# A change to a kernel

A Trainium2 kernel in raw Bass. Each change is traced through the code before it is run; then its result is given, and at the end why.

## The inputs

From the reference program:

~~~python
D_MODEL = 1024
BATCH = 1
SEQ = 256
DEPTH = 2
HYENA_WIDTH = D_MODEL // 2
HYENA_ORDER = 2
SHORT_CONV = 3
FILTER_EMB = 33
FILTER_HIDDEN = 64
HYENA_TARGET = 1e-2
FAST_DECAY_PCT = 0.3
SLOW_DECAY_PCT = 1.5
N_DIFF_HEADS = 4
DIFF_HEAD_DIM = 64
DIFF_V_DIM = 2 * DIFF_HEAD_DIM
QK_WIDTH = N_DIFF_HEADS * 2 * DIFF_HEAD_DIM
ATTN_WIDTH = N_DIFF_HEADS * DIFF_V_DIM
ROPE_THETA = 10000.0
Q_BLOCK = 128
N_BRANCHES = 2
IN_WIDTH = 3 * HYENA_WIDTH + 2 * QK_WIDTH + ATTN_WIDTH + N_BRANCHES * D_MODEL
D_FF = 2752
N_EXPERTS = 8
TOP_K = 2
MOE_BLOCK = 128
N_DENSE = (DEPTH + 1) // 2
N_MOE = DEPTH // 2
RMS_EPS = 1e-6
kernel_name = "hybrid_hyena_diffattn_moe_encoder"
F32 = jnp.float32
~~~

The reference program's inputs, by name, type and shape:

~~~text
x: float32 [1, 256, 1024]
norm_mix: float32 [2, 1024]
w_in: float32 [2, 1024, 5120]
conv_w: float32 [2, 3, 1536]
w_f1: float32 [2, 33, 64]
b_f1: float32 [2, 64]
freq1: float32 [2, 64]
w_f2: float32 [2, 64, 64]
b_f2: float32 [2, 64]
freq2: float32 [2, 64]
w_f3: float32 [2, 64, 2048]
hy_bias: float32 [2, 2, 512]
q_norm: float32 [2, 64]
k_norm: float32 [2, 64]
lam_q1: float32 [2, 64]
lam_k1: float32 [2, 64]
lam_q2: float32 [2, 64]
lam_k2: float32 [2, 64]
subln_g: float32 [2, 128]
w_hy_o: float32 [2, 512, 1024]
w_at_o: float32 [2, 512, 1024]
w_out: float32 [2, 1024, 1024]
norm_ffn: float32 [2, 1024]
w_dense_gate: float32 [1, 1024, 2752]
w_dense_up: float32 [1, 1024, 2752]
w_dense_down: float32 [1, 2752, 1024]
w_router: float32 [1, 1024, 8]
w_moe_gate: float32 [1, 8, 1024, 2752]
w_moe_up: float32 [1, 8, 1024, 2752]
w_moe_down: float32 [1, 8, 2752, 1024]
~~~

## The kernel

This version passes the check below. Parts that the changes do not touch are left out, as marked.

~~~python
from contextlib import ExitStack
import numpy as np
import concourse.bass as bass
from concourse import mybir
ALU = mybir.AluOpType
ACT = mybir.ActivationFunctionType
AX_X = mybir.AxisListType.X
F32 = mybir.dt.float32
F32R = mybir.dt.float32r
I32 = mybir.dt.int32
P = 128
D = 1024
T = 256
TB = T // P
DEPTH = 2
HW = D // 2
KD = D // P
NH, DH, DV = 4, 64, 128
FE, FH = 33, 64
FF = 2752
NE, TOPK = 8, 2
EPS = 1e-6
SLAB = 2048
RAW_SLOTS, SPLIT_SLOTS = 6, 3
CHUNK = 256
NCH = FF // CHUNK
TAIL = FF - NCH * CHUNK
MIX_SLABS = 28
FFN_SLABS = 36
CAP = 96
XTRA = (T * TOPK) // (CAP + 1)
NBLK = NE + XTRA
SLOT_ROWS = -(-(NBLK + 2) * CAP // P) * P
FIRST = {("mix", 0): 0, ("ffn", 0): MIX_SLABS, ("mix", 1): MIX_SLABS + FFN_SLABS,
         ("ffn", 1): 2 * MIX_SLABS + FFN_SLABS}
STAGES = [("mix", 0), ("ffn", 0), ("mix", 1), ("ffn", 1)]
LENGTH = {"mix": MIX_SLABS, "ffn": FFN_SLABS}
def raw_place(stage, p):
    return p + (RAW_SLOTS - MIX_SLABS % RAW_SLOTS if stage[0] == "mix" else 0)
def raw_slot(stage, p):
    return raw_place(stage, p) % RAW_SLOTS
def width_of(stage, p):
    return 4 * CHUNK if stage[0] == "ffn" and p < 4 else SLAB
FFN_WIDTHS = [4 * CHUNK] * 4 + [SLAB] * 27 + [8 * TAIL] * 2 + [SLAB, D]
SLAB_AT = [P * sum(FFN_WIDTHS[:p]) for p in range(FFN_SLABS)] + [3 * FF * D]
def uses_before(stage):
    total = [0] * RAW_SLOTS
    for s in STAGES[:STAGES.index(stage)]:
        for p in range(LENGTH[s[0]]):
            total[raw_slot(s, p)] += 1
    return total
def raw_value(stage, p):
    before = sum(raw_slot(stage, q) == raw_slot(stage, p) for q in range(p))
    return 16 * (uses_before(stage)[raw_slot(stage, p)] + before + 1)
def back(stage, p):
    every = [(s, q) for s in STAGES[:3] + [("ffn", 1)] for q in range(LENGTH[s[0]])]
    n = every.index((stage, p))
    return next((b for b in range(1, n + 1) if raw_slot(*every[n - b]) == raw_slot(stage, p)), None)
CHUNKS = ["v", "x1", "q", "x2", "k", "av", "g0", "g1", "g2", "g3"]
COLUMN = {"x1": 0, "x2": 512, "v": 1024, "q": 1536, "k": 2048, "av": 2560,
          "g0": 3072, "g1": 3584, "g2": 4096, "g3": 4608}
PLAN = [("hf0", [0, 1, 2, 3]), ("ht", [4, 5, 6, 7]), ("ft0", [0, 1, 2, 3]),
# ... lines 63 to 71 left out
PLAN_MOE = [("rt", [0, 1]), ("pos", [1])]
NEXT_HIDDEN = {"mT": ("n1", [4]), "wo1": ("n2", [6])}
def plan(layer):
    steps = [("f1", [0]), ("f2", [1])] if layer == 0 else []
    for step in PLAN:
        if layer + 1 < DEPTH and step[0] in NEXT_HIDDEN:
            steps.append(NEXT_HIDDEN[step[0]])
        steps.append(step)
    return steps + (PLAN_MOE if layer == 1 else [])
BANKS = dict(plan(0) + plan(1))
LAST_SLAB = {}
# ... lines 83 to 85 left out
def turns(counted):
    count, out = [0] * 8, {}
    for layer in range(DEPTH):
        for step, banks in plan(layer):
            for b in banks:
                count[b] += int(counted(step))
                out[layer, step, b] = count[b]
    return out
FILLS = turns(lambda step: step not in LAST_SLAB)
DRAINS = turns(lambda step: 1)
ROUND = 12582912.0
TWO_PI = (6.28125, 0.0019350051879882812, 3.019916050561733e-07)
PI_BELOW = 3.1415925
Q_FIRST = [0, NCH + 1]
LAMBDA_INIT = [0.8 - 0.6 * float(np.exp(-0.3 * layer)) for layer in range(DEPTH)]
PAR_CONV, PAR_GM, PAR_GF, PAR_QN, PAR_KN, PAR_SUB = 0, 36, 44, 52, 116, 180
PAR_N = PAR_SUB + DV
MOEC_TRI, MOEC_ONES, MOEC_TRIL, MOEC_E, MOEC_BASE, MOEC_BACK = 0, P, 2 * P, 2 * P + 64, 2 * P + 72, 2 * P + 80
MOEC_IOTA = 2 * P + 88
MOEC_N = MOEC_IOTA + CAP
def trunk(nc, x_in, slabs, par_d, lamv_d, wf1_d, wf2_d, bf_d, wf3_d, hyb_d, nffn_d, wr_d,
          cst_d, dft_d, decay_d, zt_d, moec_d, slot_h, slot_y, out):
    ctx = ExitStack()
    def sb(name, shape, dt=F32):
        return ctx.enter_context(nc.sbuf_tensor(name, shape, dt))
    def region(name, floats, variants):
        found = {}
        for variant in variants:
            inner = ExitStack()
            for n, shape, dt in variant:
                found[n] = inner.enter_context(nc.sbuf_tensor(n, shape, dt))
            assert sum(int(np.prod(s[1:])) for _, s, _ in variant) <= floats, name
            inner.close()
        sb(name, [P, floats])
        return found
    semaphores = {}
    def sem(name):
        if name not in semaphores:
            semaphores[name] = ctx.enter_context(nc.semaphore(name))
        return semaphores[name]
    RAW = sb("raw", [P, RAW_SLOTS, SLAB])
    HI = sb("w_hi", [P, SPLIT_SLOTS, SLAB], F32R)
    LO = sb("w_lo", [P, SPLIT_SLOTS, SLAB], F32R)
    X = sb("x", [P, TB, D])
    HTH = sb("hT_hi", [P, KD, T], F32R)
    HTL = sb("hT_lo", [P, KD, T], F32R)
    TMP = sb("tmp", [P, 1024])
    IDENT = sb("ident", [P, P])
    ROPE = sb("rope", [P, 2, TB, 32])
    PAR = sb("par", [P, PAR_N])
    STAT = sb("stat", [P, 96])
    LAM = sb("lam", [P, 8])
    HALF = sb("minus_half", [P, 16])
    DIAG = TMP[:, 256:512].rearrange("p (t q) -> p t q", t=TB)
    SQUARES = sb("squares", [P, DV])
    R = {}
# ... lines 142 to 169 left out
    FSP = sb("filters", [P, 2, 2, 2, 512])
    HG = FSP[:, 0].rearrange("p a b c -> p a (b c)")
    DFT = sb("dft", [P, 2, 2, TB, P])
    X_SQUARED, UPAD, QT, KT = R["x_squared"], R["upad"], R["qT"], R["kT"]
    CONV, YS = R["conv"], R["ys"]
    XV, QKV, GATES = R["xv"], R["qkv"], R["gates"]
    PS = [ctx.enter_context(nc.psum_tensor(f"bank{b}", [P, 512], F32)) for b in range(8)]
# ... lines 177 to 181 left out
    turned, act_hi_ready, act_lo_ready = sem("act_turned"), sem("act_hi_ready"), sem("act_lo_ready")
    tok_loaded, tok_turned = sem("tok_loaded"), sem("tok_turned")
    g_hi_ready, g_lo_ready = sem("g_hi_ready"), sem("g_lo_ready")
    y_taken, y_free = sem("y_taken"), sem("y_free")
    class Steps:
        def __init__(self, eng, name):
            self.eng, self.own, self.count, self.last = eng, sem(name), 0, None
        def do(self, ins, signal=None, value=None):
            if signal is None:
                self.count += 1
                signal, value = self.own, self.count
            ins.then_inc(signal, 1)
            self.last = (signal, value)
        def settle(self):
            if self.last is not None:
                self.eng.wait_ge(*self.last)
    def event(name, layer):
        return sem(f"{name}_{layer}")
    def wait_filled(eng, layer, step, i):
        b = BANKS[step][i]
        if step in LAST_SLAB:
            eng.wait_ge(slab_used, FIRST["mix", layer] + LAST_SLAB[step] + 1)
        else:
            eng.wait_ge(filled[b], FILLS[layer, step, b])
    def bank(step, i):
        return PS[BANKS[step][i]]
    def gate_up_banks(layer):
        return (lambda tb, parity: PS[2 * parity + tb]) if layer == 0 else (lambda tb, parity: PS[parity])
    def turn_bank(layer, parity):
        return PS[2 * parity] if layer == 0 else PS[2]
    def drain_of(layer, step, i):
        b = BANKS[step][i]
        return drained[b], DRAINS[layer, step, b]
    def wait_drained(eng, layer, step, i):
        eng.wait_ge(*drain_of(layer, step, i))
    S_MAX, S_NEG, S_SUM, S_FAC = (STAT[:, 64 + 4 * i:68 + 4 * i] for i in range(4))
    def router(dve, v, tt, ts, stt):
        vec = nc.vector
        lg, cmp, cmp2, rank = R["lg"], R["cmp"], R["cmp2"], R["rank"]
        sel1, sel2, sel, tv, place, far = (R[k] for k in ("sel1", "sel2", "sel", "tv", "place", "far"))
        cnt, over, jump, nbf, chosen = (R[k] for k in ("cnt", "over", "jump", "nbf", "chosen"))
        tril = R["moec"][:, MOEC_TRIL:MOEC_TRIL + 64].rearrange("p (a b) -> p a b", a=NE)
        base, back_row = (R["moec"][:, at:at + NE] for at in (MOEC_BASE, MOEC_BACK))
        iota = R["moec"][:, MOEC_IOTA:MOEC_IOTA + CAP]
        def flat(ap):
            return ap.rearrange("p a b -> p (a b)")
        def per_token(ap):
            return ap.unsqueeze(1).broadcast_to([P, TB, NE])
        def reduce(dst, src, signal=None, value=None):
            v.do(vec.tensor_reduce(dst, src, AX_X, ALU.add), signal, value)
        v.do(vec.memset(nbf[:, :], 0.0))
        for tb in range(TB):
            wait_filled(dve, 1, "rt", tb)
            reduce(lg[:, tb, :], bank("rt", tb)[:, 0:2 * NE].rearrange("p (a e) -> p e a", a=2), *drain_of(1, "rt", tb))
        for tb in range(TB):
# ... lines 237 to 239 left out
        tt(cmp[:, :, :, :], other, own, ALU.is_gt)
        tt(cmp2[:, :, :, :], other, own, ALU.is_equal)
        v.settle()
        for tb in range(TB):
# ... lines 244 to 248 left out
        v.settle()
        ts(sel1[:, :, :], rank[:, :, :], 0.0, None, ALU.is_equal)
        ts(sel2[:, :, :], rank[:, :, :], 1.0, None, ALU.is_equal)
        v.settle()
        tt(sel[:, :, :], sel1[:, :, :], sel2[:, :, :], ALU.add, sem("sel_ready"), 1)
        tt(cmp[:, :, 0, :], sel1[:, :, :], lg[:, :, :], ALU.mult)
        tt(cmp[:, :, 1, :], sel2[:, :, :], lg[:, :, :], ALU.mult)
        v.settle()
        reduce(tv[:, 0, :], cmp[:, :, 0, :])
        reduce(tv[:, 1, :], cmp[:, :, 1, :])
        v.settle()
        tt(tv[:, 2, :], tv[:, 1, :], tv[:, 0, :], ALU.subtract)
        v.settle()
        tt(tv[:, 2, :], tv[:, 2, :], STAT[:, 4:4 + TB], ALU.mult, sem("top_diff"), 1)
        for tb in range(TB):
            stt(HG[:, tb, :], X[:, tb, :], STAT[:, 4 + tb:5 + tb], R["g_row"][:, :], ALU.mult, ALU.mult,
                sem("h_scaled"), tb + 1)
        wait_filled(dve, 1, "pos", 0)
        counted = bank("pos", 0)[:, 0:TB * NE].rearrange("p (t e) -> p t e", t=TB)
        stt(R["place0"][:, :], counted[:, :, 0], 1.0, sel[:, :, 0].bitcast(F32), ALU.add, ALU.mult)
        total = bank("pos", 0)[:, TB * NE:(TB + 1) * NE]
        ts(over[:, :], total, float(CAP), None, ALU.is_gt)
        v.settle()
        for tb in range(TB):
            ts(R["psel"][:, tb, :], iota, R["place0"][:, tb:tb + 1], None, ALU.is_equal, None, sem("psel_ready"), tb + 1)
        stt(over[:, :], total, float(2 * CAP), over[:, :], ALU.is_gt, ALU.add, *drain_of(1, "pos", 0))
        v.settle()
        reduce(nbf[:, 0:1], over[:, :])
        tt(place[:, :, :], counted, per_token(base), ALU.add)
        ts(far[:, :, :], counted, float(CAP), None, ALU.is_ge)
        v.settle()
        ts(nbf[:, 0:1], nbf[:, 0:1], float(NE), None, ALU.add)
        tt(cmp[:, 0, :, :], over[:, :].unsqueeze(1).broadcast_to([P, NE, NE]), tril, ALU.mult)
        v.settle()
        v.do(vec.tensor_copy(R["nbi"][:, :], nbf[:, :]), sem("blocks_known"), 1)
        reduce(cnt[:, :], cmp[:, 0, :, :])
        v.settle()
        stt(jump[:, :], cnt[:, :], float(CAP), back_row, ALU.mult, ALU.add)
        v.settle()
        tt(far[:, :, :], far[:, :, :], per_token(jump[:, :]), ALU.mult)
# ... lines 289 to 295 left out
        v.settle()
        v.do(vec.tensor_copy(R["rowi"][:, :, :], R["rowf"][:, :, :]), sem("rows_known"), 1)
    def router_rest(dve, v, tt, ts, stt):
        vec = nc.vector
        tv, cnt, over, oh, prod, nbf = (R[k] for k in ("tv", "cnt", "over", "oh", "prod", "nbf"))
        erow = R["moec"][:, MOEC_E:MOEC_E + NE]
        tt(R["end"][:, :], cnt[:, :], over[:, :], ALU.add)
        v.settle()
        for j in range(XTRA):
            ts(R["within"][:, j, :], R["end"][:, :], float(j), None, ALU.is_gt)
        v.settle()
        for j in range(XTRA):
            stt(oh[:, j, :], cnt[:, :], float(j), R["within"][:, j, :], ALU.is_le, ALU.mult)
        v.settle()
        tt(prod[:, 0:XTRA, :], oh[:, 0:XTRA, :], erow.unsqueeze(1).broadcast_to([P, XTRA, NE]), ALU.mult)
        v.settle()
        v.do(vec.tensor_reduce(nbf[:, NE:NBLK], prod[:, 0:XTRA, :], AX_X, ALU.add))
        v.settle()
        v.do(vec.tensor_copy(R["nbe"][:, :], nbf[:, :]), sem("experts_known"), 1)
        dve.wait_ge(sem("top_exp"), 1)
        ts(tv[:, 4, :], tv[:, 3, :], 1.0, None, ALU.add)
        v.settle()
        v.do(vec.reciprocal(tv[:, 5, :], tv[:, 4, :]))
        v.settle()
        tt(tv[:, 6, :], tv[:, 3, :], tv[:, 5, :], ALU.mult)
    def load_hidden(eng, layer):
        for dst, src in ((R["zT"][:, :], zt_d), (R["wf1"][:, :], wf1_d[layer]), (R["bf"][:, :], bf_d[layer]),
                         (R["wf2"][:, :], wf2_d[layer])):
            eng.dma_start(dst, src).then_inc(event("hidden_loaded", layer), 16)
    def load_parameters(eng, layer):
        for dst, src in ((R["lamv"][:, :, :].rearrange("p a b -> p (a b)"),
                          lamv_d[layer:layer + 1, :].to_broadcast([P, 4 * DH])),
                         (R["wf3"][:, :], wf3_d[layer]),
                         (R["decay"][:, :, :, :].rearrange("p a b c -> p (a b c)"), decay_d),
                         (R["hyb"][:, :], hyb_d[layer:layer + 1, :]),
                         (PAR[:, :], par_d[layer])):
            eng.dma_start(dst, src).then_inc(event("par_loaded", layer), 16)
    block = ctx.enter_context(nc.Block())
    @block.sync
    def _(sp):
        def put(slot, dst, src, free):
            if free is not None:
                sp.wait_ge(lo_ready, free)
            sp.dma_start(dst, src).then_inc(raw_loaded[slot], 16)
# ... lines 340 to 346 left out
        for layer in range(DEPTH):
# ... lines 348 to 355 left out
            def slab(e, p, n, at, width, rows=P):
                slot = p % RAW_SLOTS
                put(slot, RAW[0:rows, slot, 0:width],
                    blocks[e, at].rearrange("o (p n) -> p (o n)", p=rows), n - RAW_SLOTS + 1)
            def block_slabs(n0, e, b=None):
                for p in range(4):
                    slab(e, p, n0 + p, slice(p * P * 4 * CHUNK, (p + 1) * P * 4 * CHUNK), 4 * CHUNK)
                with sp.Fori(0, 4) as i:
                    for j in range(6):
                        at = sp.snap(SLAB_AT[4 + j] + 6 * P * SLAB * i)
                        slab(e, 4 + j, sp.snap(n0 + 6 * i) + 4 + j, bass.ds(at, P * SLAB), SLAB)
                if b is not None:
                    sp.wait_ge(sem("slots_filled"), 16 * TOPK * TB)
                    sp.wait_ge(tok_turned, 2 * b + 2)
                    sp.dma_start(R["tok"][0:CAP, :], slot_h[bass.ds(sp.snap(CAP * b + 2 * CAP), CAP), :])\
                        .then_inc(tok_loaded, 16)
                    sp.wait_ge(y_taken, 2 * b + 2)
                    sp.dma_start(slot_y[bass.ds(sp.snap(CAP * b), CAP), :], R["y"][0:CAP, :]).then_inc(y_free, 16)
                for p in range(28, FFN_SLABS):
                    rows = TAIL - P if p == FFN_SLABS - 1 else P
                    slab(e, p, n0 + p, slice(SLAB_AT[p], SLAB_AT[p + 1]), (SLAB_AT[p + 1] - SLAB_AT[p]) // rows, rows)
            if layer == 0:
                block_slabs(first, slice(0, 1))
# ... lines 379 to 390 left out
        sp.wait_ge(y_taken, 2 * nb + 2)
        sp.dma_start(slot_y[bass.ds(sp.snap(CAP * nb), CAP), :], R["y"][0:CAP, :]).then_inc(sem("last_y_stored"), 16)
        out_rows = out.rearrange("(p t) d -> p t d", t=TB)
        for tb in range(TB):
# ... lines 395 to 398 left out
    def _(pool):
        g = Steps(pool, "pool_steps")
        def rstd(layer, name, src, dst, n, width):
            pool.wait_ge(event(f"{name}_ss", layer), 1)
            if width == D:
                g.do(nc.gpsimd.tensor_tensor(dst, src, STAT[:, TB:2 * TB], ALU.add))
                g.settle()
                src = dst
            g.do(nc.gpsimd.tensor_scalar(dst, src, 1.0 / width, EPS, ALU.mult, ALU.add))
            g.settle()
            s = event(f"{name}_rstd", layer)
            g.do(nc.gpsimd.tensor_tensor(dst, dst, HALF[:, 0:n], ALU.pow), s, 1)
        g.do(nc.gpsimd.memset(HALF[:, :], -0.5))
        g.settle()
        for layer in range(DEPTH):
# ... lines 414 to 429 left out
            if layer == 1:
                wait_filled(pool, layer, "yaT", 1)
                pool.dma_start(R["g_row"][:, :], nffn_d.to_broadcast([P, D])).then_inc(sem("moe_loaded"), 16)
                pool.dma_start(R["wr"][:, :, :], wr_d.rearrange("(k p) e -> p k e", p=P)).then_inc(sem("moe_loaded"), 16)
                pool.dma_start(R["moec"][:, :], moec_d).then_inc(sem("moe_loaded"), 16)
# ... lines 435 to 437 left out
        pool.wait_ge(y_free, 32)
        pool.wait_ge(sem("h_scaled"), TB)
        pool.wait_ge(sem("rows_known"), 1)
        for k in range(TOPK):
# ... lines 442 to 445 left out
        for tb in range(TB):
# ... lines 447 to 451 left out
    def _(act):
        a = Steps(act, "act_steps")
        done = [0]
        def copy(dst, src, signal=None, value=None, **kw):
            a.do(nc.scalar.activation(dst, src, ACT.Copy, **kw), signal, value)
        def split(n, slot_value, raw_slot, split_slot, width=SLAB):
            act.wait_ge(raw_loaded[raw_slot], slot_value)
            if not isinstance(n, int) or n >= SPLIT_SLOTS:
                act.wait_ge(slab_used, n - (SPLIT_SLOTS - 1))
            nc.scalar.activation(HI[:, split_slot, 0:width], RAW[:, raw_slot, 0:width], ACT.Copy)\
              .then_inc(hi_ready, 1)
        def split_to(last, stage):
            first = FIRST[stage]
            while done[0] <= min(last, first + LENGTH[stage[0]] - 1):
                n = done[0]
                p = n - first
                split(n, raw_value(stage, p), raw_slot(stage, p), n % SPLIT_SLOTS, width_of(stage, p))
                done[0] += 1
        for layer in range(DEPTH):
            stage = ("mix", layer)
            first = FIRST[stage]
            def ahead(step):
                split_to(first + LAST_SLAB[step] + 2, stage)
            def evac(step, i, dst, src=None, **kw):
                wait_filled(act, layer, step, i)
                copy(dst, bank(step, i)[:, :] if src is None else src, *drain_of(layer, step, i), **kw)
            def squares(i, name):
                tb, half = i // 2, i % 2
                cols = slice(half * 512, (half + 1) * 512)
                a.do(nc.scalar.activation(X_SQUARED[:, tb, cols], X[:, tb, cols], ACT.Square,
                                          accum_out=STAT[:, TB * half + tb:TB * half + tb + 1]),
                     *((event(f"{name}_ss", layer), 1) if i == 3 else (None, None)))
            def sine(which, j):
                act.wait_ge(event("sin_arg", which), j + 1)
                a.do(nc.scalar.activation(R["hdn"][:, j, :], R["rnd"][:, :], ACT.Sin),
                     event("sin_done", which), j + 1)
# ... lines 488 to 580 left out
            def turned_h(i):
                wait_filled(act, layer, "fht", i)
                for j in range(2):
                    kd = 2 * i + j
                    copy(HTH[:, kd, :], bank("fht", i)[:, j * T:(j + 1) * T], event("fht_hi", layer), kd + 1,
                         scale=PAR[:, PAR_GF + kd:PAR_GF + kd + 1])
# ... lines 587 to 610 left out
            def ffn_split(p, n0, r0, width=SLAB):
                split(n0 + p, 16 * (uses[p % RAW_SLOTS] + p // RAW_SLOTS + 1) + r0, p % RAW_SLOTS,
                      (first + p) % SPLIT_SLOTS, width)
            tbs, rows = (TB, P) if layer == 0 else (1, CAP)
            gate_up_bank = gate_up_banks(layer)
            def silu(q, n, parity, width=CHUNK):
                act.wait_ge(slab_used, n + 1)
                if not isinstance(q, int) or q:
                    act.wait_ge(act_done, q)
                for tb in range(tbs):
                    src = gate_up_bank(tb, parity)[0:rows, 0:width]
                    scale = STAT[:, 4 + tb:5 + tb] if layer == 0 else 1.0
                    ins = nc.scalar.activation(R["silu"][0:rows, tb, 0:width], src, ACT.Silu, scale=scale)
                ins.then_inc(silu_done, 1)
            def turned_hi(q, parity):
                act.wait_ge(turned, q + 1)
                nc.scalar.activation(R["act_hi"][:, :, 0:tbs * rows], turn_bank(layer, parity)[:, 0:2 * tbs * rows].rearrange("p (k t) -> p k t", k=2),
                                     ACT.Copy).then_inc(act_hi_ready, 1)
            def clear(table):
                act.dma_start(table.rearrange("(b p) d -> p b d", p=P),
                              X_SQUARED[:, 0, :].unsqueeze(1).broadcast_to([P, SLOT_ROWS // P, D])).then_inc(y_free, 16)
            def turned_tokens_hi(b):
                for i in range(2):
                    act.wait_ge(tok_turned, 2 * b + i + 1)
                    nc.scalar.activation(HTH[:, 4 * i:4 * i + 4, 0:CAP],
                                         PS[6 + i][:, 0:4 * CAP].rearrange("p (k t) -> p k t", k=4), ACT.Copy)\
                        .then_inc(g_hi_ready, 1)
            def take_y(b):
                act.wait_ge(slab_used, FFN_SLABS * b + first)
                act.wait_ge(y_free, 16 * b + 32)
                nc.scalar.activation(R["y"][0:CAP, 0:512], PS[4][0:CAP, :], ACT.Copy).then_inc(y_taken, 1)
            def ffn_block(b, is_moe):
                n0 = act.snap(FFN_SLABS * b + first) if is_moe else first
                r0 = act.snap(16 * (FFN_SLABS // RAW_SLOTS) * b) if is_moe else 0
                qb = act.snap((NCH + 1) * b + Q_FIRST[layer]) if is_moe else Q_FIRST[layer]
                if is_moe:
                    ffn_split(2, n0, r0, 4 * CHUNK)
                ffn_split(3, n0, r0, 4 * CHUNK)
                if is_moe:
                    take_y(b)
                ffn_split(4, n0, r0)
                ffn_split(5, n0, r0)
                silu(qb, n0 + 3, 0)
                ffn_split(6, n0, r0)
                def chunk(p, q, parity, n0, r0, width=SLAB):
                    turned_hi(q - 1, 1 - parity)
                    ffn_split(p + 3, n0, r0, width)
                    silu(q, n0 + p + 1, parity)
                    ffn_split(p + 4, n0, r0, width)
                    ffn_split(p + 5, n0, r0, width)
                if not is_moe:
                    act.wait_ge(sem("zeros_ready"), 1)
                    clear(slot_h)
                with act.Fori(0, 4) as i:
                    n0i, r0i = act.snap(n0 + 6 * i), act.snap(r0 + 16 * i)
                    qi = act.snap(qb + 2 * i)
                    chunk(4, qi + 1, 1, n0i, r0i)
                    chunk(7, qi + 2, 0, n0i, r0i)
                if not is_moe:
                    clear(slot_y)
                turned_hi(qb + NCH - 2, 0)
                ffn_split(31, n0, r0, 8 * TAIL)
                silu(qb + NCH - 1, n0 + 29, 1)
                ffn_split(32, n0, r0, 8 * TAIL)
                ffn_split(33, n0, r0)
                turned_hi(qb + NCH - 1, 1)
                ffn_split(34, n0, r0, D)
                silu(qb + NCH, n0 + 32, 0, TAIL)
                ffn_split(35, n0, r0, D)
                turned_hi(qb + NCH, 0)
                if is_moe:
                    ffn_split(FFN_SLABS, n0, r0, 4 * CHUNK)
                    turned_tokens_hi(b + 1)
                    ffn_split(FFN_SLABS + 1, n0, r0, 4 * CHUNK)
            if layer == 0:
                act.wait_ge(event("norm_ffn_rstd", 0), 1)
                ffn_block(0, False)
                done[0] = FIRST["mix", 1]
            else:
                turned_tokens_hi(0)
                act.wait_ge(sem("blocks_known"), 1)
                nb = act.value_load(R["nbi"][0:1, 0:1], min_val=NE, max_val=NBLK)
                with act.Fori(0, nb) as b:
                    ffn_block(b, True)
                take_y(nb)
    @block.vector
    def _(dve):
        v = Steps(dve, "dve_steps")
        vec = nc.vector
        done = [0]
        def tt(dst, in0, in1, op, signal=None, value=None):
            v.do(vec.tensor_tensor(dst, in0, in1, op), signal, value)
        def ts(dst, in0, s1, s2, op0, op1=None, signal=None, value=None):
            v.do(vec.tensor_scalar(dst, in0, s1, s2, op0, *([op1] if op1 else [])), signal, value)
        def stt(dst, in0, s, in1, op0, op1, signal=None, value=None):
            v.do(vec.scalar_tensor_tensor(out=dst, in0=in0, scalar=s, in1=in1, op0=op0, op1=op1), signal, value)
        def split(n, raw_slot, split_slot, width=SLAB):
            dve.wait_ge(hi_ready, n + 1)
            vec.tensor_tensor(LO[:, split_slot, 0:width], RAW[:, raw_slot, 0:width],
                              HI[:, split_slot, 0:width].bitcast(F32), ALU.subtract).then_inc(lo_ready, 1)
        def split_to(last, stage):
            first = FIRST[stage]
            while done[0] <= min(last, first + LENGTH[stage[0]] - 1):
                n = done[0]
                split(n, raw_slot(stage, n - first), n % SPLIT_SLOTS, width_of(stage, n - first))
                done[0] += 1
        def flat(ap):
            return ap.rearrange("p a b -> p (a b)")
        for layer in range(DEPTH):
            stage = ("mix", layer)
            first = FIRST[stage]
            def sine_arg(which, step, j):
                dve.wait_ge(event("hidden_loaded", which), 4 * 16)
                wait_filled(dve, layer, step, 0)
                arg, rnd = R["arg"][:, :], R["rnd"][:, :]
                ts(arg, bank(step, 0)[0:FH, 0:T], R["bf"][:, 2 * j:2 * j + 1], R["bf"][:, 2 * j + 1:2 * j + 2],
                   ALU.add, ALU.mult, *drain_of(layer, step, 0))
                v.settle()
                ts(rnd, arg, float(np.float32(0.5 / np.pi)), ROUND, ALU.mult, ALU.add)
                v.settle()
                ts(rnd, rnd, ROUND, None, ALU.subtract)
                for part in TWO_PI:
                    v.settle()
                    stt(arg, rnd, -part, arg, ALU.mult, ALU.add)
                v.settle()
                ts(rnd, arg, PI_BELOW, -PI_BELOW, ALU.min, ALU.max, event("sin_arg", which), j + 1)
# ... lines 737 to 747 left out
            def diagonal(name, ready):
                dve.wait_ge(event(f"{name}_rstd", layer), 1)
                for tb in range(TB):
                    ts(DIAG[:, tb, :], IDENT[:, :], STAT[:, 4 + tb:5 + tb], None, ALU.mult, None,
                       event(ready, layer), tb + 1)
# ... lines 753 to 756 left out
            def turned_h(i):
                dve.wait_ge(event("fht_hi", layer), 2 * i + 2)
                for j in range(2):
                    kd = 2 * i + j
                    stt(HTL[:, kd, :], bank("fht", i)[:, j * T:(j + 1) * T], PAR[:, PAR_GF + kd:PAR_GF + kd + 1],
                        HTH[:, kd, :].bitcast(F32), ALU.mult, ALU.subtract,
                        *(drain_of(layer, "fht", i) if j else (None, None)))
# ... lines 764 to 792 left out
            def butterflies(step, low, high):
                for ri in range(2):
                    wait_drained(dve, layer, step, 2 * ri + 1)
                    even = bank(step, 2 * ri)[:, :]
                    tt(low[:, ri, :], even, high[:, ri, :], ALU.add)
                    v.settle()
                    tt(high[:, ri, :], *((high[:, ri, :], even) if ri else (even, high[:, ri, :])), ALU.subtract,
                       *drain_of(layer, step, 2 * ri))
            t0, t1 = TMP[:, 0:512], TMP[:, 512:1024]
            def multiply_spectra(o, kt):
                re, im = YS[:, kt, 0, :], YS[:, kt, 1, :]
                v.settle()
                tt(t0, FSP[:, kt, o, 1, :], im, ALU.mult)
                tt(t1, FSP[:, kt, o, 1, :], re, ALU.mult)
                v.settle()
                tt(re, FSP[:, kt, o, 0, :], re, ALU.mult)
                tt(im, FSP[:, kt, o, 0, :], im, ALU.mult)
                v.settle()
                tt(re, re, t0, ALU.subtract)
                tt(im, im, t1, ALU.add)
            def even_odd_spectra(o):
                v.settle()
                tt(t0, YS[:, 0, 0, :], YS[:, 1, 0, :], ALU.subtract)
                tt(t1, YS[:, 0, 1, :], YS[:, 1, 1, :], ALU.subtract)
                v.settle()
                tt(YS[:, 0, 0, :], YS[:, 0, 0, :], YS[:, 1, 0, :], ALU.add)
                tt(YS[:, 0, 1, :], YS[:, 0, 1, :], YS[:, 1, 1, :], ALU.add, event("ys_ready", layer), o + 1)
            for step, _ in PLAN:
# ... lines 821 to 961 left out
                elif step[:2] == "wo":
                    if step == "wo1":
                        turned_h(0)
                        turned_h(1)
                        if layer == 1:
                            dve.wait_ge(sem("wr_hi_ready"), 1)
                            tt(R["wr_parts"][:, :, 1, :], R["wr"][:, :, :], R["wr_parts"][:, :, 0, :].bitcast(F32), ALU.subtract,
                               sem("wr_lo_ready"), 1)
                        split_to(FIRST["ffn", layer] + 1, ("ffn", layer))
# ... lines 971 to 982 left out
            if layer == 1:
                dve.wait_ge(sem("moe_loaded"), 48)
            tbs, rows = (TB, P) if layer == 0 else (1, CAP)
            gate_up_bank = gate_up_banks(layer)
            def mult(q, parity, width=CHUNK):
                dve.wait_ge(silu_done, q + 1)
                for tb in range(tbs):
                    up = gate_up_bank(tb, parity)[0:rows, width:2 * width]
                    silu, to = R["silu"][0:rows, tb, 0:width], R["act"][0:rows, tb, 0:width]
                    if layer == 0:
                        ins = vec.scalar_tensor_tensor(out=to, in0=up, scalar=STAT[:, 4 + tb:5 + tb], in1=silu,
                                                       op0=ALU.mult, op1=ALU.mult)
                    else:
                        ins = vec.tensor_tensor(to, silu, up, ALU.mult)
                ins.then_inc(act_done, 1)
            def turned_lo(q, parity):
                dve.wait_ge(act_hi_ready, q + 1)
                vec.tensor_tensor(R["act_lo"][:, :, 0:tbs * rows],
                                  turn_bank(layer, parity)[:, 0:2 * tbs * rows].rearrange("p (k t) -> p k t", k=2),
                                  R["act_hi"][:, :, 0:tbs * rows].bitcast(F32), ALU.subtract).then_inc(act_lo_ready, 1)
            def turned_tokens_lo(b):
                for i in range(2):
                    dve.wait_ge(g_hi_ready, 2 * b + i + 1)
                    vec.tensor_tensor(HTL[:, 4 * i:4 * i + 4, 0:CAP],
                                      PS[6 + i][:, 0:4 * CAP].rearrange("p (k t) -> p k t", k=4),
                                      HTH[:, 4 * i:4 * i + 4, 0:CAP].bitcast(F32), ALU.subtract).then_inc(g_lo_ready, 1)
            def take_y(b):
                dve.wait_ge(slab_used, FFN_SLABS * b + first)
                dve.wait_ge(y_free, 16 * b + 32)
                vec.tensor_copy(R["y"][0:CAP, 512:1024], PS[5][0:CAP, :]).then_inc(y_taken, 1)
            def ffn_split(p, n0, width=SLAB):
                split(n0 + p, p % FFN_SLABS % RAW_SLOTS, (first + p) % SPLIT_SLOTS, width)
            def ffn_block(b, is_moe):
                n0 = dve.snap(FFN_SLABS * b + first) if is_moe else first
                qb = dve.snap((NCH + 1) * b + Q_FIRST[layer]) if is_moe else Q_FIRST[layer]
                if is_moe:
                    ffn_split(2, n0, 4 * CHUNK)
                ffn_split(3, n0, 4 * CHUNK)
                if is_moe:
                    take_y(b)
                ffn_split(4, n0)
                mult(qb, 0)
                ffn_split(5, n0)
                ffn_split(6, n0)
                def chunk(p, q, parity, n0):
                    turned_lo(q - 1, 1 - parity)
                    ffn_split(p + 3, n0)
                    mult(q, parity)
                    ffn_split(p + 4, n0)
                    ffn_split(p + 5, n0)
                with dve.Fori(0, 4) as i:
                    n0i, qi = dve.snap(n0 + 6 * i), dve.snap(qb + 2 * i)
                    chunk(4, qi + 1, 1, n0i)
                    chunk(7, qi + 2, 0, n0i)
                turned_lo(qb + NCH - 2, 0)
                ffn_split(31, n0, 8 * TAIL)
                mult(qb + NCH - 1, 1)
                ffn_split(32, n0, 8 * TAIL)
                ffn_split(33, n0)
                turned_lo(qb + NCH - 1, 1)
                ffn_split(34, n0, D)
                mult(qb + NCH, 0, TAIL)
                ffn_split(35, n0, D)
                turned_lo(qb + NCH, 0)
                if is_moe:
                    ffn_split(FFN_SLABS, n0, 4 * CHUNK)
                    turned_tokens_lo(b + 1)
                    ffn_split(FFN_SLABS + 1, n0, 4 * CHUNK)
            if layer == 0:
                ffn_block(0, False)
                dve.wait_ge(slab_used, first + FFN_SLABS)
                for i in range(4):
                    tb, half = i // 2, slice((i % 2) * 512, (i % 2) * 512 + 512)
                    tt(X[:, tb, half], X[:, tb, half], PS[4 + i][:, :], ALU.add,
                       event("ffn_added", 0), i + 1)
                done[0] = FIRST["mix", 1]
            else:
                router(dve, v, tt, ts, stt)
                turned_tokens_lo(0)
                router_rest(dve, v, tt, ts, stt)
                nb = dve.value_load(R["nbi"][0:1, 0:1], min_val=NE, max_val=NBLK)
                with dve.Fori(0, nb) as b:
                    ffn_block(b, True)
                take_y(nb)
                for tb in range(TB):
                    for k in range(TOPK):
                        dve.wait_ge(sem(f"got{k}_{tb}"), 16)
                        v.settle()
                        stt(X[:, tb, :], R["got"][:, k, tb, :], R["tv"][:, 5 + k, tb:tb + 1], X[:, tb, :],
                            ALU.mult, ALU.add, *((sem("combined"), tb + 1) if k else (None, None)))
    @block.tensor
    def _(pe):
        mm = nc.tensor.matmul
        def hi_terms(out_, left, right, start):
            mm(out_, left[0], right[0], start=start, stop=False)
            mm(out_, left[1], right[1], start=False, stop=False)
        def bank_free(layer, step, i):
            b = BANKS[step][i]
            if DRAINS[layer, step, b] > 1:
                pe.wait_ge(drained[b], DRAINS[layer, step, b] - 1)
        def fill(layer, step, i, ins):
            ins.then_inc(filled[BANKS[step][i]], 1)
        def turn(dst, src):
            return nc.tensor.transpose(dst, src, IDENT[:, :])
        def w_parts(n_mod, lo, hi):
            return HI[:, n_mod, lo:hi], LO[:, n_mod, lo:hi]
        def project(layer, step, n, k0, nk, start, stop, turned_w, turned_by=None):
            s = n % SPLIT_SLOTS
            pe.wait_ge(hi_ready, n + 1)
            for k in range(nk):
# ... lines 1093 to 1095 left out
                if turned_w:
                    for m in range(4):
                        w_hi, _ = w_parts(s, k * 512 + m * P, k * 512 + (m + 1) * P)
                        hi_terms(bank(step, m)[:, 0:T], (w_hi, w_hi), (HTH[:, kd, :], HTL[:, kd, :]), start and k == 0)
                else:
                    w_hi, _ = w_parts(s, k * 512, (k + 1) * 512)
                    for tb in range(TB):
                        tok = slice(tb * P, (tb + 1) * P)
                        hi_terms(bank(step, tb)[:, :], (HTH[:, kd, tok], HTL[:, kd, tok]), (w_hi, w_hi), start and k == 0)
            pe.wait_ge(lo_ready, n + 1)
            for k in range(nk):
# ... lines 1107 to 1118 left out
        def hold_clock(n):
            for _ in range(n):
                mm(PS[4][:, 0:2 * P], DFT[:, 0, 0, 0, :], DFT[:, 0, 1, :, :].rearrange("p a b -> p (a b)"), start=True, stop=True)
        def turn_h(layer, i):
            for tb in range(TB):
                wait_drained(pe, layer, f"wo{i // 2}", tb)
            bank_free(layer, "fht", i)
            for j in range(4):
                kd, tb = 2 * i + j // 2, j % 2
                ins = turn(bank("fht", i)[:, j * P:(j + 1) * P], X[:, tb, kd * P:(kd + 1) * P])
            fill(layer, "fht", i, ins)
        for layer in range(DEPTH):
# ... lines 1131 to 1290 left out
            def gate_up(n, s, k0, nk, width, q, parity, turned_by=None):
                pe.wait_ge(hi_ready, n + 1)
                for k in range(nk):
# ... lines 1294 to 1297 left out
                    for tb in range(tbs):
                        tok = slice(tb * rows, (tb + 1) * rows)
                        hi_terms(gate_up_bank(tb, parity)[0:rows, 0:2 * width],
                                 (HTH[:, kd, tok], HTL[:, kd, tok]), (w_hi, w_hi), kd == 0)
                pe.wait_ge(lo_ready, n + 1)
                for k in range(nk):
                    kd = k0 + k
                    _, w_lo = w_parts(s, k * 2 * width, (k + 1) * 2 * width)
                    for tb in range(tbs):
                        tok = slice(tb * rows, (tb + 1) * rows)
                        ins = mm(gate_up_bank(tb, parity)[0:rows, 0:2 * width], HTH[:, kd, tok], w_lo,
                                 start=False, stop=kd == KD - 1)
                ins.then_inc(slab_used, 1)
            def turn_act(q, parity, width=CHUNK):
                pe.wait_ge(act_done, q + 1)
                for k in range(2):
                    h = min(P, width - k * P)
                    for tb in range(tbs):
                        at = (k * tbs + tb) * rows
                        ins = nc.tensor.transpose(turn_bank(layer, parity)[0:h, at:at + rows], R["act"][0:rows, tb, k * P:k * P + h],
                                                  IDENT[0:rows, 0:rows])
                ins.then_inc(turned, 1)
            def down(n, s, q, start, stop=False, tiles=((0, P), (1, P))):
                def term(left, right, first=False, last=False):
                    for j, (k, h) in enumerate(tiles):
                        for tb in range(tbs):
                            tok = slice(tb * rows, (tb + 1) * rows)
                            for half in range(2):
                                at = j * D + half * 512
                                ins = mm(PS[4 + 2 * tb + half][0:rows, :], left[0:h, k, tok], right[0:h, s, at:at + 512],
                                         start=first and k == 0, stop=last and k == 1)
                    return ins
                pe.wait_ge(hi_ready, n + 1)
                pe.wait_ge(act_hi_ready, q + 1)
                term(R["act_hi"], HI, first=start)
                pe.wait_ge(act_lo_ready, q + 1)
                term(R["act_lo"], HI)
                pe.wait_ge(lo_ready, n + 1)
                term(R["act_hi"], LO, last=stop).then_inc(slab_used, 1)
            def pick_tokens():
                pe.wait_ge(sem("psel_ready"), TB)
                pe.wait_ge(sem("h_scaled"), TB)
                for i in range(2):
                    for k in range(4):
                        kd = 4 * i + k
                        for tb in range(TB):
                            ins = mm(PS[6 + i][:, k * CAP:(k + 1) * CAP], HG[:, tb, kd * P:(kd + 1) * P],
                                     R["psel"][:, tb, :], start=tb == 0, stop=tb == TB - 1)
                    ins.then_inc(tok_turned, 1)
            def turn_tokens(b):
                pe.wait_ge(tok_loaded, 16 * b + 16)
                for i in range(2):
                    for k in range(4):
                        kd = 4 * i + k
                        ins = nc.tensor.transpose(PS[6 + i][:, k * CAP:(k + 1) * CAP],
                                                  R["tok"][0:CAP, kd * P:(kd + 1) * P], IDENT[0:CAP, 0:CAP])
                    ins.then_inc(tok_turned, 1)
            def ffn_block(b, is_moe):
                n0 = pe.snap(FFN_SLABS * b + first) if is_moe else first
                qb = pe.snap((NCH + 1) * b + Q_FIRST[layer]) if is_moe else Q_FIRST[layer]
                def slot(p):
                    return (first + p) % SPLIT_SLOTS
                if is_moe:
                    pe.wait_ge(g_lo_ready, 2 * b + 2)
                for part in range(4):
                    gate_up(n0 + part, slot(part), 2 * part, 2, CHUNK, qb, 0, None if is_moe else "fht")
                    if part == 0 and not is_moe:
                        turn_h(0, 2)
                        turn_h(0, 3)
                def pair(n0, qb, start):
                    for j in range(2):
                        p, q = 4 + 3 * j, qb + 1 + j
                        gate_up(n0 + p, slot(p), 0, 4, CHUNK, q, 1 - j)
                        if is_moe and start and j == 0:
                            pe.wait_ge(y_taken, 2 * b + 2)
                        turn_act(q - 1, j)
                        gate_up(n0 + p + 1, slot(p + 1), 4, 4, CHUNK, q, 1 - j)
                        down(n0 + p + 2, slot(p + 2), q - 1, start and j == 0)
                pair(n0, qb, True)
                with pe.Fori(1, 4) as i:
                    pair(pe.snap(n0 + 6 * i), pe.snap(qb + 2 * i), False)
                q = qb + NCH - 1
                gate_up(n0 + 28, slot(28), 0, 4, CHUNK, q, 1)
                turn_act(q - 1, 0)
                gate_up(n0 + 29, slot(29), 4, 4, CHUNK, q, 1)
                down(n0 + 30, slot(30), q - 1, False)
                gate_up(n0 + 31, slot(31), 0, 4, TAIL, q + 1, 0)
                turn_act(q, 1)
                gate_up(n0 + 32, slot(32), 4, 4, TAIL, q + 1, 0)
                down(n0 + 33, slot(33), q, False)
                turn_act(q + 1, 0, TAIL)
                if is_moe:
                    turn_tokens(b)
                down(n0 + 34, slot(34), q + 1, False, tiles=((0, P),))
                down(n0 + 35, slot(35), q + 1, False, True, tiles=((1, TAIL - P),))
# ... lines 1393 to 1419 left out
    both = np.stack([decay, decay])
    both[1, 0] = 0
    both = both.reshape(2, P, TB, HW).transpose(1, 2, 0, 3).reshape(P, 4 * HW)
# ... lines 1423 to 1432 left out
def mixer_slabs(w_in, w_hy, w_at, w_out):
    found = []
    for c in CHUNKS:
        for k in (0, 4):
            found.append(w_in[k * P:(k + 4) * P, COLUMN[c]:COLUMN[c] + 512])
    for w in (w_hy, w_at):
        for h in range(2):
            found.append(w[:, h * 512:(h + 1) * 512])
    for h in range(2):
        for k in (0, 4):
            found.append(w_out[k * P:(k + 4) * P, h * 512:(h + 1) * 512])
    return np.stack([f.reshape(4, P, 512).transpose(1, 0, 2).reshape(P, SLAB) for f in found])
def ffn_slabs(gate, up, down):
    def gate_up(k0, nk, col):
        both = np.stack([w[k0 * P:(k0 + nk) * P, col].reshape(nk, P, -1) for w in (gate, up)], axis=2)
        return both.transpose(1, 0, 2, 3).ravel()
    def rows(c):
        return down[c * CHUNK:(c + 1) * CHUNK].reshape(2, P, D).transpose(1, 0, 2).ravel()
    found = [gate_up(2 * part, 2, slice(0, CHUNK)) for part in range(4)]
    for c in range(1, NCH + 1):
        col = slice(c * CHUNK, min((c + 1) * CHUNK, FF))
        found += [gate_up(0, 4, col), gate_up(4, 4, col), rows(c - 1)]
    return np.concatenate(found + [down[NCH * CHUNK:].ravel()])
def kernel(**inputs):
# ... lines 1457 to 1467 left out
    ins = dict(
        x=a["x"][0], par=par,
        lamv=np.concatenate([a["lam_q1"], a["lam_k1"], a["lam_q2"], a["lam_k2"]], axis=1),
        wf1=a["w_f1"], wf2=a["w_f2"],
        bf=np.stack([a["b_f1"], a["freq1"], a["b_f2"], a["freq2"]], axis=2),
        wf3=a["w_f3"], hyb=a["hy_bias"].reshape(DEPTH, 2 * HW), nffn=a["norm_ffn"][1:2], wr=a["w_router"][0],
# ... lines 1474 to 1482 left out
    for name, value in ins.items():
        value = np.ascontiguousarray(value)
        arrays[f"in_{name}"] = value
        aps[name] = nc.dram_tensor(f"in_{name}", value.shape, mybir.dt.from_np(value.dtype), kind="ExternalInput").ap()
    out = nc.dram_tensor("out_x", (T, D), F32, kind="ExternalOutput").ap()
    slot_h, slot_y = (nc.dram_tensor(name, (SLOT_ROWS, D), F32, kind="Internal").ap() for name in ("slot_h", "slot_y"))
# ... lines 1489 to 1494 left out
~~~

## The check

Each version is built for the chip and then run in the instruction-level simulator with its race detector on. The run must end, and the outputs must be finite and agree with the reference within bounds. A version can fail by a data race, a semaphore race, a deadlock, NaN or inf, wrong values, a read of memory that it has not written, or a refusal by the build. The simulator fills memory that was never written with NaN and refuses most reads of bytes that still belong to an earlier tile.

## Change 1, to the kernel above

~~~diff
--- before.py
+++ after.py
@@ -260,9 +260,6 @@
         tt(tv[:, 2, :], tv[:, 1, :], tv[:, 0, :], ALU.subtract)
         v.settle()
         tt(tv[:, 2, :], tv[:, 2, :], STAT[:, 4:4 + TB], ALU.mult, sem("top_diff"), 1)
-        for tb in range(TB):
-            stt(HG[:, tb, :], X[:, tb, :], STAT[:, 4 + tb:5 + tb], R["g_row"][:, :], ALU.mult, ALU.mult,
-                sem("h_scaled"), tb + 1)
         wait_filled(dve, 1, "pos", 0)
         counted = bank("pos", 0)[:, 0:TB * NE].rearrange("p (t e) -> p t e", t=TB)
         stt(R["place0"][:, :], counted[:, :, 0], 1.0, sel[:, :, 0].bitcast(F32), ALU.add, ALU.mult)
@@ -270,7 +267,8 @@
         ts(over[:, :], total, float(CAP), None, ALU.is_gt)
         v.settle()
         for tb in range(TB):
-            ts(R["psel"][:, tb, :], iota, R["place0"][:, tb:tb + 1], None, ALU.is_equal, None, sem("psel_ready"), tb + 1)
+            ts(R["psel"][:, tb, :], iota, R["place0"][:, tb:tb + 1], STAT[:, 4 + tb:5 + tb], ALU.is_equal, ALU.mult,
+               sem("psel_ready"), tb + 1)
         stt(over[:, :], total, float(2 * CAP), over[:, :], ALU.is_gt, ALU.add, *drain_of(1, "pos", 0))
         v.settle()
         reduce(nbf[:, 0:1], over[:, :])
@@ -366,7 +364,7 @@
                         slab(e, 4 + j, sp.snap(n0 + 6 * i) + 4 + j, bass.ds(at, P * SLAB), SLAB)
                 if b is not None:
                     sp.wait_ge(sem("slots_filled"), 16 * TOPK * TB)
-                    sp.wait_ge(tok_turned, 2 * b + 2)
+                    sp.wait_ge(g_lo_ready, 2 * b + 2)
                     sp.dma_start(R["tok"][0:CAP, :], slot_h[bass.ds(sp.snap(CAP * b + 2 * CAP), CAP), :])\
                         .then_inc(tok_loaded, 16)
                     sp.wait_ge(y_taken, 2 * b + 2)
@@ -629,9 +627,15 @@
             def clear(table):
                 act.dma_start(table.rearrange("(b p) d -> p b d", p=P),
                               X_SQUARED[:, 0, :].unsqueeze(1).broadcast_to([P, SLOT_ROWS // P, D])).then_inc(y_free, 16)
+            def picked_hi():
+                for kd in range(KD):
+                    if kd % 2 == 0:
+                        act.wait_ge(sem("picked"), kd // 2 + 1)
+                    nc.scalar.activation(HTH[:, kd, 0:CAP], PS[6 + kd // 4][:, kd % 4 * CAP:(kd % 4 + 1) * CAP], ACT.Copy,
+                                         scale=PAR[:, PAR_GF + kd:PAR_GF + kd + 1]).then_inc(sem("picked_hi"), 1)
             def turned_tokens_hi(b):
                 for i in range(2):
-                    act.wait_ge(tok_turned, 2 * b + i + 1)
+                    act.wait_ge(tok_turned, 2 * b + i - 1)
                     nc.scalar.activation(HTH[:, 4 * i:4 * i + 4, 0:CAP],
                                          PS[6 + i][:, 0:4 * CAP].rearrange("p (k t) -> p k t", k=4), ACT.Copy)\
                         .then_inc(g_hi_ready, 1)
@@ -687,7 +691,7 @@
                 ffn_block(0, False)
                 done[0] = FIRST["mix", 1]
             else:
-                turned_tokens_hi(0)
+                picked_hi()
                 act.wait_ge(sem("blocks_known"), 1)
                 nb = act.value_load(R["nbi"][0:1, 0:1], min_val=NE, max_val=NBLK)
                 with act.Fori(0, nb) as b:
@@ -1000,9 +1004,20 @@
                 vec.tensor_tensor(R["act_lo"][:, :, 0:tbs * rows],
                                   turn_bank(layer, parity)[:, 0:2 * tbs * rows].rearrange("p (k t) -> p k t", k=2),
                                   R["act_hi"][:, :, 0:tbs * rows].bitcast(F32), ALU.subtract).then_inc(act_lo_ready, 1)
+            def scale_rows(tb):
+                stt(HG[:, tb, :], X[:, tb, :], STAT[:, 4 + tb:5 + tb], R["g_row"][:, :], ALU.mult, ALU.mult,
+                    sem("h_scaled"), tb + 1)
+            def picked_lo():
+                for kd in range(KD):
+                    dve.wait_ge(sem("picked_hi"), kd + 1)
+                    ins = vec.scalar_tensor_tensor(out=HTL[:, kd, 0:CAP], in0=PS[6 + kd // 4][:, kd % 4 * CAP:(kd % 4 + 1) * CAP],
+                                                   scalar=PAR[:, PAR_GF + kd:PAR_GF + kd + 1],
+                                                   in1=HTH[:, kd, 0:CAP].bitcast(F32), op0=ALU.mult, op1=ALU.subtract)
+                    if kd % 4 == 3:
+                        ins.then_inc(g_lo_ready, 1)
             def turned_tokens_lo(b):
                 for i in range(2):
-                    dve.wait_ge(g_hi_ready, 2 * b + i + 1)
+                    dve.wait_ge(g_hi_ready, 2 * b + i - 1)
                     vec.tensor_tensor(HTL[:, 4 * i:4 * i + 4, 0:CAP],
                                       PS[6 + i][:, 0:4 * CAP].rearrange("p (k t) -> p k t", k=4),
                                       HTH[:, 4 * i:4 * i + 4, 0:CAP].bitcast(F32), ALU.subtract).then_inc(g_lo_ready, 1)
@@ -1058,7 +1073,9 @@
                 done[0] = FIRST["mix", 1]
             else:
                 router(dve, v, tt, ts, stt)
-                turned_tokens_lo(0)
+                scale_rows(0)
+                picked_lo()
+                scale_rows(1)
                 router_rest(dve, v, tt, ts, stt)
                 nb = dve.value_load(R["nbi"][0:1, 0:1], min_val=NE, max_val=NBLK)
                 with dve.Fori(0, nb) as b:
@@ -1336,14 +1353,12 @@
                 term(R["act_hi"], LO, last=stop).then_inc(slab_used, 1)
             def pick_tokens():
                 pe.wait_ge(sem("psel_ready"), TB)
-                pe.wait_ge(sem("h_scaled"), TB)
-                for i in range(2):
-                    for k in range(4):
-                        kd = 4 * i + k
-                        for tb in range(TB):
-                            ins = mm(PS[6 + i][:, k * CAP:(k + 1) * CAP], HG[:, tb, kd * P:(kd + 1) * P],
-                                     R["psel"][:, tb, :], start=tb == 0, stop=tb == TB - 1)
-                    ins.then_inc(tok_turned, 1)
+                for kd in range(KD):
+                    for tb in range(TB):
+                        ins = mm(PS[6 + kd // 4][:, kd % 4 * CAP:(kd % 4 + 1) * CAP], X[:, tb, kd * P:(kd + 1) * P],
+                                 R["psel"][:, tb, :], start=tb == 0, stop=tb == TB - 1)
+                    if kd % 2:
+                        ins.then_inc(sem("picked"), 1)
             def turn_tokens(b):
                 pe.wait_ge(tok_loaded, 16 * b + 16)
                 for i in range(2):
~~~

### Trace

1. The hunks, in order.
   - Router: the two HG writes (`h_scaled`) leave their place before `pos`.
   - Router: `psel` gains a second scalar, `STAT[:, 4 + tb:5 + tb]`, with `ALU.mult`.
   - SP: the wait before the `R["tok"]` load moves from `tok_turned` to `g_lo_ready`, value 2b+2.
   - ACT: new `picked_hi` (PS[6], PS[7], HTH, PAR, semaphores `picked` and `picked_hi`). The `turned_tokens_hi` wait drops by 2, and `picked_hi()` replaces `turned_tokens_hi(0)`.
   - DVE: new `scale_rows` and `picked_lo` (HTL, `g_lo_ready`). The `turned_tokens_lo` wait drops by 2, and the call order becomes scale 0, picked_lo, scale 1.
   - PE: `pick_tokens` loses the `h_scaled` wait, reads X instead of HG, and signals `picked` after each odd kd.

2. HG writes moved. Does any reader of HG lose its order? PE no longer reads HG. Pool still has `pool.wait_ge(sem("h_scaled"), TB)` before its scatters. `scale_rows(0)` and `scale_rows(1)` raise it to 1 and then 2. `scale_rows` reads X, STAT and `g_row`, and `dve.wait_ge(sem("moe_loaded"), 48)` precedes the router. Closed for Pool.

3. `psel`. For tb=0 the value is (iota == place0[0]) * STAT[:,4], for tb=1 the same with STAT[:,5]. Both scalars are [P,1] fp32 operands in SBUF, and the output is [P,96]. Is STAT ready? The earlier `tt(tv[:, 2, :], tv[:, 2, :], STAT[:, 4:4 + TB], ...)` already reads it on this queue. `place0` is written before the `v.settle()` that precedes the loop. Legal and ordered.

4. Values. PE computes sum over tokens of X[t, kd*128+m] * psel[t, slot], which is x * rstd in transposed form. The gain then comes from `PAR[:, PAR_GF + kd:PAR_GF + kd + 1]`, the column that `turned_h` uses for the FFN norm's gain. Rows d = kd*128+m match partition m of column kd. The order of multiplications changes only rounding. The first expert block therefore gets the same h.

5. Accumulation. Bank 6 gets kd 0..3 at columns 0:96, 96:192, 192:288 and 288:384; bank 7 gets kd 4..7. Each kd runs tb=0 with start and tb=1 with stop before the next kd starts. Does the start of kd=1 harm kd=0? The Trainium skill's PSUM page says that `first_mm` clears bits, not data, and group kd=0 is complete. Sums are intact.

6. Counts. `picked` rises after kd=1, 3, 5, 7 to 1, 2, 3, 4. ACT waits kd//2+1: kd=0 waits 1, kd=2 waits 2, kd=6 waits 4. `picked_hi` rises once per kd to 8, and DVE waits kd+1. `g_lo_ready` rises at kd=3 and kd=7, to 2. PE's block 0 waits `2 * b + 2` = 2. Met.

7. Later blocks. `turn_tokens(b)` makes `tok_turned` 2b+1 and 2b+2. `turned_tokens_hi(b+1)` waits 2(b+1)+i-1 = 2b+1+i: for b=0 that is 1, 2; for b=3 it is 7, 8. `g_hi_ready` now rises only there, so DVE's 2b+1+i matches also. `g_lo_ready` then reaches 2b+4, which is what PE wants at block b+1. The last trip is consistent in the same way.

8. SP's new wait. Could `tok` be overwritten while PE transposes it? For b=1, `g_lo_ready` 4 follows DVE's lo(1), which follows ACT's hi(1), which follows `tok_turned` 2, after both groups of `turn_tokens(0)`. For b=0, value 2 follows all picks. The chain is stronger than before. Does it close a cycle? `g_lo_ready` 2b+2 is reached before PE begins block b, so SP never waits for its own load. No deadlock.

9. Buffers reused. HTH may still be read by PE's router matmuls when ACT writes it; `picked` comes from later PE matmuls, and the Trainium skill's TensorE page states that MATMULs complete in program order. HTL is written only after `picked_hi`, so it has the same cover. X is rewritten only in the final combine, long after `picked`. `turn_tokens(0)` rewrites PS[6] and PS[7] after PE's wait on `g_lo_ready` 2. These close.

10. PSUM during the pick. The old code signalled once per bank: four kd groups, then `ins.then_inc(tok_turned, 1)`. ACT read bank 6 while PE was in bank 7. What holds PE now after kd=1? The new loop has no wait inside it:
    `mm(PS[6 + kd // 4][:, kd % 4 * CAP:...` then `if kd % 2: ins.then_inc(sem("picked"), 1)`.
    At kd=1 `picked` is 1. ACT leaves `act.wait_ge(sem("picked"), 1)` and reads PS[6][:, 0:96], then PS[6][:, 96:192]. PE issues kd=2 at once into PS[6][:, 192:288] and kd=3 into 288:384. Bytes are disjoint, but the bank and all four quadrants are the same: the output has 128 partitions and starts at 0. No semaphore orders ACT's kd=0 read against PE's kd=2 write. The pattern repeats in bank 7 with ACT on kd=4 and PE on kd=6.

11. ACT against DVE. ACT's kd=0 raises `picked_hi` to 1. DVE then reads PS[6][:, 0:96] in `picked_lo`, while ACT, already past `picked` 1, reads PS[6][:, 96:192] for kd=1. Again one bank, two engines, nothing between them. `scale_rows(0)` may delay DVE's first read, but it orders nothing against PE or ACT. At kd=3 ACT goes on to bank 7, yet kd 0 to 2 of DVE lie beside ACT's reads of bank 6.

12. Does disjointness of columns rescue it? The Trainium skill's PSUM page says that every pairing of two of these engines on one bank and quadrant raises the collision error, at disjoint columns too and for two reads as well, and that the guard has to be by bank. `turned_h` in the passing code fits that: ACT raises `fht_hi` per kd, but DVE waits `2 * i + 2`, until ACT has finished the whole bank. `take_y` gives PS[4] to ACT and PS[5] to DVE. The new code departs from this scheme in steps 10 and 11.

13. Remaining places. `scale=PAR[...]` on ACT and the scalar operand of DVE's stt have the forms `turned_h` uses, and the stt takes only one tensor from PSUM. The lines that call `pick_tokens`, the dtype of `psel` and parts of router are left out; no printed line shows a fault there.

14. Weighing. Counts, values, SP's wait and the reused buffers hold. The unordered same-bank accesses in banks 6 and 7 are present on every schedule in the sense that no wait separates them, and PE's next matmul follows the signal immediately. They are met in the pick, before any expert block. The forecast is a data race of the PSUM bank kind. What remains uncertain is whether the check tests by bank or only by bytes; by bytes alone nothing found here would fail.

Verdict before the run: it fails with a data race (chance of passing: 35 in 100).

### Result

The version failed with a data race.

~~~text
PsumBankConflict: PSUM bank conflict (core 0): Activation READ(bank6) and the earlier PE WRITE(bank6) both use PSUM bank 6, partitions 0-31, and nothing orders them: the earlier instruction is PE instruction #2893 and engine Activation is only synchronized with PE instructions through #2889.
Prior Instruction I-6353 :  PE Matmult out=[dt.float32@bank6_set+288:[[512, 128], [1, 96]]] in=[dt.float32@psel_set+96:[[192, 128], [1, 96]], dt.float32@x_set+1408:[[2048, 128], [1, 128]]] start_tensor_calc=False stop_tensor_calc=True tile_size=(128, 128) tile_position=(0, 0)  update:S[picked]++1
Current Instruction I-1541 : ACT Activation wait:S[picked]>=1 out=[dt.float32r@hT_hi_set:[[2048, 128], [1, 96]]] in=[dt.float32@bank6_set:[[512, 128], [1, 96]], 0, dt.float32@par_set+44:[[308, 128], [1, 1]], 0] func=ActivationFunctionType.Copy  update:S[picked_hi]++1
~~~

## Trying a fix

Step 10 names it: I-1541 is ACT's kd=0 read after `picked` 1; PE #2893 (I-6353) writes kd=3, tb=1, at bank6+288, beyond the covered #2889, kd=1. Step 11's ACT-DVE overlap is the same slip. Both handoffs need whole banks.

~~~diff
--- before.py
+++ after.py
@@ -630,6 +630,6 @@
             def picked_hi():
                 for kd in range(KD):
-                    if kd % 2 == 0:
-                        act.wait_ge(sem("picked"), kd // 2 + 1)
+                    if kd % 4 == 0:
+                        act.wait_ge(sem("picked"), kd // 4 + 1)
                     nc.scalar.activation(HTH[:, kd, 0:CAP], PS[6 + kd // 4][:, kd % 4 * CAP:(kd % 4 + 1) * CAP], ACT.Copy,
                                          scale=PAR[:, PAR_GF + kd:PAR_GF + kd + 1]).then_inc(sem("picked_hi"), 1)
@@ -1010,5 +1010,5 @@
             def picked_lo():
                 for kd in range(KD):
-                    dve.wait_ge(sem("picked_hi"), kd + 1)
+                    dve.wait_ge(sem("picked_hi"), kd // 4 * 4 + 4)
                     ins = vec.scalar_tensor_tensor(out=HTL[:, kd, 0:CAP], in0=PS[6 + kd // 4][:, kd % 4 * CAP:(kd % 4 + 1) * CAP],
                                                    scalar=PAR[:, PAR_GF + kd:PAR_GF + kd + 1],
@@ -1358,5 +1358,5 @@
                         ins = mm(PS[6 + kd // 4][:, kd % 4 * CAP:(kd % 4 + 1) * CAP], X[:, tb, kd * P:(kd + 1) * P],
                                  R["psel"][:, tb, :], start=tb == 0, stop=tb == TB - 1)
-                    if kd % 2:
+                    if kd % 4 == 3:
                         ins.then_inc(sem("picked"), 1)
             def turn_tokens(b):
~~~

`picked` now rises to 1 and 2 after the last matmul of banks 6 and 7, matching ACT's waits. DVE waits for `picked_hi` 4 and 8, so it enters each bank after ACT has left it. `g_lo_ready` still reaches 2, and no wait cycle appears. The main risk is a hidden overlap of `scale_rows(1)` with block 0 through regions whose lines are left out; a pass is likely. Chance of passing: 85 in 100.

The patched version passed the check.

The pass confirms that whole-bank handoffs end the reported conflict. The patch cures it by order: ACT takes a bank once PE has filled it, and DVE takes it after ACT. It gives up the change's `picked` signal per kd pair, so the engines overlap only across banks. The hunk with DVE's wait was not tested alone, and the patched version was not run on a chip. The risk guessed from left-out lines did not show.

## Why change 1 failed

The rule is that two engines may not use one PSUM bank and quadrant unordered, even at disjoint columns; the Trainium skill's PSUM page states it. Before the change, `tok_turned` rose once per bank, after its four kd groups, and `g_hi_ready` rose once per bank, after ACT's copy of it.

A chip would be harmed if the accesses overlap, which is likely as PE runs straight on: the PSUM page gives `PSUM_COLLISION`, status 1004 and wrong data for colliding reads.

The trace in hindsight. The forecast was right. Step 10 decided it, with the pair of engines and the bank that were reported; the message names kd=3's matmul where the step named kd=2's first.

Step 11 is false in "At kd=3 ACT goes on to bank 7": 3 // 4 is 0, so kd=3 is still in bank 6 and kd=4 is the first in bank 7. Its finding stands: DVE after `picked_hi` 1 can share bank 6 with ACT's kd=1. No run reported that pair; the patched version does not have it, because DVE waits for 4 and 8.

The failing run settles step 14's doubt: the check goes by bank, not bytes. Step 9's router reads of HTH rest on left-out lines.

To carry over. When a change makes a semaphore signal finer than one PSUM bank, check for each consumer whether another engine, the producer or a reader, still has accesses to that bank and quadrant after the signal that nothing orders against the consumer's, whatever columns they touch.
